# Moving the `v` loads and most output stores to the sync queue, with an fp32 staging buffer, DVE casts and a four-slot store ring

A Trainium2 kernel in Tile, reviewed for correctness before it was run.

## The reference

~~~python
import numpy as np
def setup_inputs():
    batch, n_heads, seq, head_dim = 8, 12, 1024, 64
    return {
        "attn_weights": np.random.randn(batch, n_heads, seq, seq).astype(np.float32),
        "v": np.random.randn(batch, n_heads, seq, head_dim).astype(np.float32),
    }
def reference(attn_weights: np.ndarray, v: np.ndarray) -> np.ndarray:
    return np.einsum('bhqs,bhsd->bhqd', attn_weights, v).astype(np.float32)
import numpy as _np_drawn
_drawn = setup_inputs
def setup_inputs():
    _np_drawn.random.seed(5946337)
    return _drawn()
~~~

## The kernel before

This version passed the check below.

~~~python
from contextlib import ExitStack
import concourse.bass as bass
import concourse.tile as tile
from concourse import bass_utils, mybir
from concourse.bass import ds, ts
from concourse._compat import with_exitstack
@with_exitstack
def kernel_body(
    ctx: ExitStack,
    tc: tile.TileContext,
    attn_weights: bass.AP,
    v: bass.AP,
    out: bass.AP,
):
    nc = tc.nc
    fp32 = mybir.dt.float32
    bf16 = mybir.dt.bfloat16
    PE, DVE, ACT = (getattr(mybir.EngineType, x) for x in ("PE", "DVE", "Activation"))
    B, H, Q, S = attn_weights.shape
    D = v.shape[-1]
    NH = B * H
    P = 128
    VH = 4
    VP = P // VH
    G = Q // VP // 2
    GH = G // 2
    HP = P // 2
    KW = S // (2 * P)
    SB = S // P
    VB = S // VP // SB
    NV = NH // VH
    NU = 2 * NV
    HELD_FROM = NV - 8
    BY_SYNC = NV - 4
    LOOPED = HELD_FROM
    NO = 8 + 2
    SMALL_AT = (33,)
    HALVED = NU - 2
    def slot(q):
        return q % 4 if q < LOOPED + 2 else q - LOOPED + 2
    attn_q = attn_weights.rearrange("b (hq four) (p r) s -> (b hq) (four p) (r s)", four=VH, p=VP)
    out_q = out.rearrange("b (hq four) (p r) d -> (b hq) (four p) (r d)", four=VH, p=VP)
    out_2 = out.rearrange("b h q d -> (b h) q d").rearrange(
        "(hq two four) (p r) d -> hq (four p) two (r d)", two=2, four=VH, p=VP
    )
    v_2 = v.rearrange("b h q d -> (b h) q d").rearrange(
        "(hq two four) (p r) d -> hq (four p) two (r d)", two=2, four=VH, p=VP
    )
    def on_dve(g):
        return g % 8 in (0, 2, 4, 5, 7)
    def count_of(g):
        return sum(on_dve(x) == on_dve(g) for x in range(g + 1))
    PER_DVE = sum(on_dve(g) for g in range(G))
    PER_ACT = G - PER_DVE
    with tc.tile_critical(no_gpsimd_drain=True):
        sem = tc.alloc_semaphore
        sb = lambda name, shape, dt: nc.alloc_sbuf_tensor(name, shape, dt).ap()
        ident = sb("ident", [P, P], fp32)
        spread = sb("spread", [P, VB, P], bf16)
        abf = [sb(f"abf{i}", [P, G, S], bf16) for i in range(2)]
        at = sb("at", [P, G, KW, P, 2], bf16)
        vr = sb("vr", [P, 2, VB, SB * D], bf16)
        vbf = sb("vbf", [P, SB, VH, D], bf16)
        ot = sb("ot", [P, GH, P], fp32)
        osb = sb("osb", [P, NO, 2 * G, D], fp32)
        v32 = osb[:, ds(NO - 2, 2)].rearrange("p n r d -> p (n r d)")
        small = sb("small", [16, 2, 16, 16], fp32)
        bank = [nc.alloc_psum_tensor(f"bank{i}", [P, 512], fp32).ap() for i in range(8)]
        pt = [b.rearrange("p (k j) -> p k j", k=KW) for b in bank[:4]]
        po = bank[4:6]
        px = bank[6:8]
        s_abf = [sem(f"s_abf{i}") for i in range(2)]
        s_second = {n: sem(f"s_second{n}") for n in range(HALVED, NU)}
        s_v0, s_v = sem("s_v0"), sem("s_v")
        s_osb = [sem(f"s_osb{i}") for i in range(2)]
        s_held, s_end, s_small = sem("s_held"), sem("s_end"), sem("s_small")
        s_t = {True: sem("s_t_dve"), False: sem("s_t_act")}
        s_sp = [sem("s_sp_dve"), sem("s_sp_act")]
        s_m = [sem("s_m_dve"), sem("s_m_act")]
        s_back = sem("s_back")
        s_cp = [sem(f"s_cp{g}") for g in range(G - 4)]
        s_last = [sem("s_last_dve"), sem("s_last_act")]
        s_ot = [sem(f"s_ot{h}") for h in range(2)]
        s_vbf = [sem(f"s_vbf{h}") for h in range(2)]
        s_out, s_fin = sem("s_out"), [sem("s_fin0"), sem("s_fin1")]
        s_memset, s_const, s_vr = sem("s_memset"), sem("s_const"), sem("s_vr")
        s_half, s_free = sem("s_half"), sem("s_free")
        pe = nc.tensor
        def transpose_g(a, g, n):
            if g >= 4:
                pe.wait_ge(s_cp[g - 4], n)
            words = a[:, g].bitcast(fp32).rearrange("p (c k) -> p k c", k=KW)
            for k in range(KW):
                last = pe.matmul(
                    out=pt[g % 4][:, k],
                    lhsT=words[:, k],
                    rhs=ident,
                    is_transpose=True,
                    start=(k == 0),
                    stop=(k == KW - 1),
                )
            last.then_inc(s_t[on_dve(g)])
        def spread_v(two, banks):
            for h, ps in enumerate(banks):
                rows = ds(h * VP, VP)
                for b in range(VB):
                    last = pe.matmul(
                        out=ps,
                        lhsT=spread[rows, b],
                        rhs=vr[rows, two, b],
                        start=(b == 0),
                        stop=(b == VB - 1),
                    )
                last.then_inc(s_sp[h % 2])
        def transpose_back(parts=((0, 4, px[0]), (4, 4, px[1]))):
            for j0, jn, ps in parts:
                for j in range(jn):
                    last = pe.matmul(
                        out=ps[:, ds(j * P, P)],
                        lhsT=ot[:, j0 + j],
                        rhs=ident,
                        is_transpose=True,
                        start=(j == 0),
                        stop=(j == jn - 1),
                    )
                last.then_inc(s_back)
        def multiply(outs, h, half):
            n = 0
            for kw in range(KW):
                for par in range(2):
                    last = pe.matmul(
                        out=outs,
                        lhsT=vbf[:, 2 * kw + par, h],
                        rhs=at[:, ds(half * GH, GH), kw, ds(h * VP, VP), par],
                        start=(n == 0),
                        stop=(n == SB - 1),
                    )
                    n += 1
            return last
        def wait_both(s, n):
            for x in s:
                pe.wait_ge(x, n)
        def pe_unit(i, n, loaded, it):
            pe.wait_ge(*loaded)
            for g in range(G):
                if g == GH:
                    pe.wait_ge(s_half, n)
                transpose_g(abf[i], g, n)
            wait_both(s_ot, n)
            if i == 0:
                pe.wait_ge(s_vr, it)
                odd = pe.snap((it - 1) % 2)
                with pe.If(odd > 0):
                    spread_v(1, po + px)
                with pe.Else():
                    spread_v(0, po + px)
                wait_both(s_vbf, it * 2)
            transpose_back()
            wait_both(s_last, n)
            for hp in range(2):
                for h in range(2):
                    for half in range(2):
                        outs = po[hp][ds(half * D, D), ds(h * GH * VP, GH * VP)]
                        last = multiply(outs, 2 * hp + h, half)
                last.then_inc(s_m[hp])
        pe.wait_ge(s_const, 1 + VH)
        with nc.Fori(1, NV + 1, 1, engines=(PE,)) as it:
            loaded = pe.snap(it * 16)
            second = pe.snap(it * 2)
            first = pe.snap(second - 1)
            pe_unit(0, first, (s_abf[0], loaded), it)
            pe_unit(1, second, (s_abf[1], loaded), it)
        wait_both(s_ot, NU + 1)
        transpose_back()
        def engine(dve):
            eng = nc.vector if dve else nc.scalar
            copy = nc.vector.tensor_copy if dve else nc.scalar.copy
            per = PER_DVE if dve else PER_ACT
            e = 0 if dve else 1
            def spread_copy(h, ps, count):
                eng.wait_ge(s_sp[e], count)
                copy(
                    out=vbf[:, :, h], in_=ps.rearrange("p (k d) -> p k d", k=SB)
                ).then_inc(s_vbf[e])
            def back_copy(rows, j0, jn, ps, count):
                eng.wait_ge(s_back, count)
                return copy(
                    out=rows.rearrange("p (half j) d -> p j half d", half=2)[:, ds(j0, jn)],
                    in_=ps[:, ds(0, jn * P)].rearrange("p (j half d) -> p j half d", half=2, d=D),
                )
            def rows_of(n):
                return osb[:, slot(n // 2), ds(n % 2 * G, G)]
            def back_copies(rows, count, free=None):
                if free is not None:
                    eng.wait_ge(s_free, free)
                for k in range(2):
                    last = back_copy(rows, 4 * k, 4, px[k], count + k + 1)
                last.then_inc(s_out)
            def copy_g(g, count):
                eng.wait_ge(s_t[dve], count)
                ins = copy(
                    out=at[:, g].rearrange("c k j two -> c (k j two)"),
                    in_=bank[g % 4].bitcast(bf16),
                )
                if g < G - 4:
                    ins.then_inc(s_cp[g])
                elif g == (G - 1 if dve else G - 2):
                    ins.then_inc(s_last[e])
            def product(count):
                eng.wait_ge(s_m[e], count)
                copy(
                    out=ot.rearrange("c j (h p) -> c h j p", h=VH)[:, ds(2 * e, 2)],
                    in_=po[e].rearrange("c (h j p) -> c h j p", h=2, j=GH),
                ).then_inc(s_ot[e])
            mine = [g for g in range(G) if on_dve(g) == dve]
            def unit(n, base, rows, free):
                of_t, of_sp, of_back, of_m = base
                for g in mine:
                    copy_g(g, of_t + (n * per + count_of(g)))
                if n % 2 == 0:
                    spread_copy(e, po[e], of_sp + (n + 1))
                    spread_copy(2 + e, px[e], of_sp + (n + 2))
                if not dve:
                    back_copies(rows, of_back + 2 * n, free)
                product(of_m + (n + 1))
            un, iters = (2, NV) if dve else (8, LOOPED // 4)
            with nc.Fori(1, iters + 1, 1, engines=(DVE if dve else ACT,)) as it:
                base = [eng.snap(it * (un * k) - un * k) for k in (per, 1, 2, 1)]
                of_free = None if dve else eng.snap(it * 2 - 1)
                for n in range(un):
                    rows = osb[:, (n - 1) // 2 % 4, ds((n - 1) % 2 * G, G)]
                    free = of_free + n // 4 if n in (1, 5) and not dve else None
                    unit(n, base, rows, free)
            for n in range(un * iters, NU):
                free = LOOPED // 2 + 1 if n == un * iters + 1 else None
                unit(n, (0, 0, 0, 0), rows_of(n - 1), free)
            k = 1 - e
            back_copy(rows_of(NU - 1), 4 * k, 4, px[k], 2 * NU + k + 1).then_inc(s_fin[k])
        nc.vector.memset(ident, 0.0).then_inc(s_memset)
        nc.vector.memset(spread, 0.0).then_inc(s_memset)
        for h in range(2):
            nc.vector.memset(ot[:, :, ds(h * HP, HP)], 0.0).then_inc(s_ot[h])
        nc.vector.wait_ge(s_v0, 16 * 4)
        nc.vector.tensor_copy(out=vr.rearrange("p two b x -> p (two b x)"), in_=v32).then_inc(s_vr, 2)
        engine(True)
        engine(False)
        pool = nc.gpsimd
        def load_attn(n):
            pieces = [(0, G)] if n < HALVED else [(0, GH), (GH, GH)]
            for g0, gn in pieces:
                pool.dma_start(
                    out=abf[n % 2][:, ds(g0, gn)].rearrange("p g s -> p (g s)"),
                    in_=attn_q[n // 2][:, ds((n % 2 * G + g0) * S, gn * S)],
                ).then_inc(s_abf[n % 2] if g0 == 0 else s_second[n], 16)
        def load_v(iv):
            pool.dma_start(
                out=vr.rearrange("p two b x -> p two (b x)"), in_=v_2[iv]
            ).then_inc(s_v, 16)
        def store(q, fours, eng, done):
            eng.wait_ge(s_out, 2 * (q + fours) + 1)
            at_slot = osb[:, ds(slot(q), fours)].rearrange("p n r d -> p n (r d)")
            eng.dma_start(
                out=out_2[q // 2] if fours == 2 else out_q[q],
                in_=at_slot if fours == 2 else at_slot[:, 0],
                **({"single_packet": True} if eng is pool else {}),
            ).then_inc(done, 16)
        def store_2(q):
            store(q, 2, pool, s_osb[q // 2 % 2] if q < HELD_FROM else s_held)
        load_attn(0)
        load_attn(1)
        pool.wait_ge(s_memset, 2)
        pool.affine_select(
            out=ident,
            in_=ident,
            compare_op=mybir.AluOpType.not_equal,
            fill=1.0,
            base=0,
            pattern=[[-1, P]],
            channel_multiplier=1,
        ).then_inc(s_const)
        for h in range(VH):
            pool.wait_ge(s_const, h + 1)
            pool.affine_select(
                out=spread[ds(h * VP, VP)],
                in_=spread[ds(h * VP, VP)],
                compare_op=mybir.AluOpType.not_equal,
                fill=1.0,
                base=0,
                pattern=[[1, VB], [-1, P]],
                channel_multiplier=VB,
            ).then_inc(s_const)
        for n in range(NU - 2):
            q, i = n // 2, n % 2
            if i == 0 and q % 2 == 1 and q + 1 < NV:
                for s in s_sp:
                    pool.wait_ge(s, 2 * q + 2)
                load_v((q + 1) // 2)
            pool.wait_ge(s_t[True], (n + 1) * PER_DVE)
            load_attn(n + 2)
            if i == 0 and q % 2 == 0 and 0 < q <= HELD_FROM:
                store_2(q - 2)
        for q in range(HELD_FROM, BY_SYNC, 2):
            store_2(q)
        pool.drain()
        v32_2 = v32.rearrange("p (two x) -> p two x", two=2)
        for two, p0, pn in ((0, 0, P), (1, 0, 96), (1, 96, 22), (1, 118, 10)):
            nc.sync.dma_start(
                out=v32_2[ds(p0, pn), two], in_=v_2[0][ds(p0, pn), two]
            ).then_inc(s_v0, 16)
        nc.sync.sem_inc(s_free, 2)
        nc.sync.wait_ge(s_const, 1 + VH)
        for n in range(-2, NU - 2):
            if n + 2 < HALVED:
                nc.sync.wait_ge(s_abf[n % 2], 16 * ((n + 2) // 2 + 1))
            else:
                nc.sync.wait_ge(s_second[n + 2], 16)
            nc.sync.sem_inc(s_half)
            if n in SMALL_AT:
                for k in range(1, 16):
                    nc.sync.dma_start(
                        out=small[0:k, SMALL_AT.index(n), k, 0 : k + 1], in_=ident[0:k, 0 : k + 1]
                    ).then_inc(s_small, 16)
            if n >= 0 and n % 2 == 0:
                q = n // 2
                if q % 2 == 1 and q + 1 < NV:
                    nc.sync.wait_ge(s_v, 16 * ((q + 1) // 2))
                    nc.sync.sem_inc(s_vr, 2)
                if q % 2 == 1 and 1 < q <= HELD_FROM:
                    nc.sync.wait_ge(s_osb[(q - 3) // 2 % 2], 16 * ((q - 3) // 4 + 1))
                    nc.sync.sem_inc(s_free)
        store(NV - 4, 2, nc.sync, s_end)
        store(NV - 2, 1, nc.sync, s_end)
        rows = osb[:, slot(NV - 1)].rearrange("p (u half j) d -> p u half j d", u=2, half=2)
        outs = out_q[NV - 1].rearrange("p (u half j d) -> p u half j d", u=2, half=2, j=GH)
        nc.sync.wait_ge(s_out, NU)
        nc.sync.dma_start(out=outs[:, 0], in_=rows[:, 0]).then_inc(s_end, 16)
        for k in range(2):
            nc.sync.wait_ge(s_fin[k], 1)
            js = ds(4 * k, 4)
            nc.sync.dma_start(out=outs[:, 1, :, js], in_=rows[:, 1, :, js]).then_inc(s_end, 16)
        for k in range(2):
            nc.sync.wait_ge(s_osb[k], 16 * (HELD_FROM // 4))
        nc.sync.wait_ge(s_held, 16 * (BY_SYNC - HELD_FROM) // 2)
        nc.sync.wait_ge(s_end, 16 * 5)
        nc.sync.wait_ge(s_small, 16 * 15 * len(SMALL_AT))
_INS = ['attn_weights', 'v']
_OUTS = [((8, 12, 1024, 64), 'float32')]
def kernel(**inputs):
    import numpy as _np
    import concourse.bacc as _bacc
    import concourse.tile as _tile
    from concourse import mybir as _mybir
    from concourse.bass_utils import run_bass_kernel_spmd as _run
    nc = _bacc.Bacc("TRN2", target_bir_lowering=False, num_devices=1)
    arrays, args = {}, []
    for name in _INS:
        a = _np.ascontiguousarray(inputs[name])
        if a.dtype.kind in "iu":
            a = a.astype(_np.int64)
        arrays[f"in_{name}_dram"] = a
        args.append(nc.dram_tensor(f"in_{name}_dram", a.shape, _mybir.dt.from_np(a.dtype), kind="ExternalInput").ap())
    for i, (shape, dtype) in enumerate(_OUTS):
        dt = _mybir.dt.from_np(_np.dtype(dtype))
        args.append(nc.dram_tensor(f"out_{i}_dram", shape, dt, kind="ExternalOutput").ap())
    with _tile.TileContext(nc) as tc:
        kernel_body(tc, *args)
    r = _run(nc, [arrays], core_ids=[0])
    got = tuple(r.results[0][f"out_{i}_dram"] for i in range(len(_OUTS)))
    return got[0]
~~~

## The change

The change takes the `v` loads and the looped output stores off the GpSimd queue, so that queue mostly streams attention weights. `v` now arrives as fp32 through the sync queue into two halves of `v32`, and DVE casts each half into `vr` two head groups ahead of use. Each looped head group's output is stored on its own from a ring of four `osb` slots, with one semaphore per slot. The first half of `v` is cast as soon as it lands, so the first spread can start early.

~~~diff
--- before.py
+++ after.py
@@ -32,21 +32,20 @@
     NU = 2 * NV
     HELD_FROM = NV - 8
     BY_SYNC = NV - 4
     LOOPED = HELD_FROM
+    RING = 4
     NO = 8 + 2
-    SMALL_AT = (33,)
+    SMALL_AT = (HELD_FROM,)
     HALVED = NU - 2
     def slot(q):
         return q % 4 if q < LOOPED + 2 else q - LOOPED + 2
     attn_q = attn_weights.rearrange("b (hq four) (p r) s -> (b hq) (four p) (r s)", four=VH, p=VP)
     out_q = out.rearrange("b (hq four) (p r) d -> (b hq) (four p) (r d)", four=VH, p=VP)
     out_2 = out.rearrange("b h q d -> (b h) q d").rearrange(
         "(hq two four) (p r) d -> hq (four p) two (r d)", two=2, four=VH, p=VP
     )
-    v_2 = v.rearrange("b h q d -> (b h) q d").rearrange(
-        "(hq two four) (p r) d -> hq (four p) two (r d)", two=2, four=VH, p=VP
-    )
+    v_q = v.rearrange("b (hq four) (p r) d -> (b hq) (four p) (r d)", four=VH, p=VP)
     def on_dve(g):
         return g % 8 in (0, 2, 4, 5, 7)
     def count_of(g):
         return sum(on_dve(x) == on_dve(g) for x in range(g + 1))
@@ -62,18 +61,18 @@
         vr = sb("vr", [P, 2, VB, SB * D], bf16)
         vbf = sb("vbf", [P, SB, VH, D], bf16)
         ot = sb("ot", [P, GH, P], fp32)
         osb = sb("osb", [P, NO, 2 * G, D], fp32)
-        v32 = osb[:, ds(NO - 2, 2)].rearrange("p n r d -> p (n r d)")
+        v32 = osb[:, ds(NO - 2, 2)].rearrange("p n r d -> p n (r d)")
         small = sb("small", [16, 2, 16, 16], fp32)
         bank = [nc.alloc_psum_tensor(f"bank{i}", [P, 512], fp32).ap() for i in range(8)]
         pt = [b.rearrange("p (k j) -> p k j", k=KW) for b in bank[:4]]
         po = bank[4:6]
         px = bank[6:8]
         s_abf = [sem(f"s_abf{i}") for i in range(2)]
         s_second = {n: sem(f"s_second{n}") for n in range(HALVED, NU)}
-        s_v0, s_v = sem("s_v0"), sem("s_v")
-        s_osb = [sem(f"s_osb{i}") for i in range(2)]
+        s_v0, s_v = sem("s_v0"), [sem(f"s_v_half{i}") for i in range(2)]
+        s_osb = [sem(f"s_osb{i}") for i in range(RING)]
         s_held, s_end, s_small = sem("s_held"), sem("s_end"), sem("s_small")
         s_t = {True: sem("s_t_dve"), False: sem("s_t_act")}
         s_sp = [sem("s_sp_dve"), sem("s_sp_act")]
         s_m = [sem("s_m_dve"), sem("s_m_act")]
@@ -212,37 +211,47 @@
                     out=ot.rearrange("c j (h p) -> c h j p", h=VH)[:, ds(2 * e, 2)],
                     in_=po[e].rearrange("c (h j p) -> c h j p", h=2, j=GH),
                 ).then_inc(s_ot[e])
             mine = [g for g in range(G) if on_dve(g) == dve]
-            def unit(n, base, rows, free):
+            def cast_v(two):
+                return nc.vector.tensor_copy(
+                    out=vr[:, two].rearrange("p b x -> p (b x)"), in_=v32[:, two]
+                ).then_inc(s_vr)
+            def unit(n, base, rows, free, of_v=None):
                 of_t, of_sp, of_back, of_m = base
                 for g in mine:
                     copy_g(g, of_t + (n * per + count_of(g)))
                 if n % 2 == 0:
                     spread_copy(e, po[e], of_sp + (n + 1))
                     spread_copy(2 + e, px[e], of_sp + (n + 2))
                 if not dve:
                     back_copies(rows, of_back + 2 * n, free)
+                if of_v is not None and n % 2 == 1:
+                    eng.wait_ge(s_v[n // 2], of_v)
+                    cast_v(n // 2)
                 product(of_m + (n + 1))
-            un, iters = (2, NV) if dve else (8, LOOPED // 4)
+            if dve:
+                for two, count in ((0, 1), (1, 4)):
+                    nc.vector.wait_ge(s_v0, 16 * count)
+                    cast_v(two)
+            un, iters = (4, NV // 2 - 1) if dve else (2 * RING, LOOPED // RING)
             with nc.Fori(1, iters + 1, 1, engines=(DVE if dve else ACT,)) as it:
                 base = [eng.snap(it * (un * k) - un * k) for k in (per, 1, 2, 1)]
-                of_free = None if dve else eng.snap(it * 2 - 1)
+                of_free = None if dve else eng.snap(it * RING - (RING - 1))
+                of_v = eng.snap(it * 16) if dve else None
                 for n in range(un):
                     rows = osb[:, (n - 1) // 2 % 4, ds((n - 1) % 2 * G, G)]
-                    free = of_free + n // 4 if n in (1, 5) and not dve else None
-                    unit(n, base, rows, free)
+                    free = of_free + n // 2 if n % 2 == 1 and not dve else None
+                    unit(n, base, rows, free, of_v)
             for n in range(un * iters, NU):
-                free = LOOPED // 2 + 1 if n == un * iters + 1 else None
+                free = n // 2 + 1 if n in (2 * LOOPED + 1, 2 * LOOPED + 3) else None
                 unit(n, (0, 0, 0, 0), rows_of(n - 1), free)
             k = 1 - e
             back_copy(rows_of(NU - 1), 4 * k, 4, px[k], 2 * NU + k + 1).then_inc(s_fin[k])
         nc.vector.memset(ident, 0.0).then_inc(s_memset)
         nc.vector.memset(spread, 0.0).then_inc(s_memset)
         for h in range(2):
             nc.vector.memset(ot[:, :, ds(h * HP, HP)], 0.0).then_inc(s_ot[h])
-        nc.vector.wait_ge(s_v0, 16 * 4)
-        nc.vector.tensor_copy(out=vr.rearrange("p two b x -> p (two b x)"), in_=v32).then_inc(s_vr, 2)
         engine(True)
         engine(False)
         pool = nc.gpsimd
         def load_attn(n):
@@ -251,22 +260,16 @@
                 pool.dma_start(
                     out=abf[n % 2][:, ds(g0, gn)].rearrange("p g s -> p (g s)"),
                     in_=attn_q[n // 2][:, ds((n % 2 * G + g0) * S, gn * S)],
                 ).then_inc(s_abf[n % 2] if g0 == 0 else s_second[n], 16)
-        def load_v(iv):
-            pool.dma_start(
-                out=vr.rearrange("p two b x -> p two (b x)"), in_=v_2[iv]
-            ).then_inc(s_v, 16)
         def store(q, fours, eng, done):
             eng.wait_ge(s_out, 2 * (q + fours) + 1)
             at_slot = osb[:, ds(slot(q), fours)].rearrange("p n r d -> p n (r d)")
             eng.dma_start(
                 out=out_2[q // 2] if fours == 2 else out_q[q],
                 in_=at_slot if fours == 2 else at_slot[:, 0],
                 **({"single_packet": True} if eng is pool else {}),
             ).then_inc(done, 16)
-        def store_2(q):
-            store(q, 2, pool, s_osb[q // 2 % 2] if q < HELD_FROM else s_held)
         load_attn(0)
         load_attn(1)
         pool.wait_ge(s_memset, 2)
         pool.affine_select(
@@ -289,46 +292,41 @@
                 pattern=[[1, VB], [-1, P]],
                 channel_multiplier=VB,
             ).then_inc(s_const)
         for n in range(NU - 2):
-            q, i = n // 2, n % 2
-            if i == 0 and q % 2 == 1 and q + 1 < NV:
-                for s in s_sp:
-                    pool.wait_ge(s, 2 * q + 2)
-                load_v((q + 1) // 2)
             pool.wait_ge(s_t[True], (n + 1) * PER_DVE)
             load_attn(n + 2)
-            if i == 0 and q % 2 == 0 and 0 < q <= HELD_FROM:
-                store_2(q - 2)
         for q in range(HELD_FROM, BY_SYNC, 2):
-            store_2(q)
+            store(q, 2, pool, s_held)
         pool.drain()
-        v32_2 = v32.rearrange("p (two x) -> p two x", two=2)
         for two, p0, pn in ((0, 0, P), (1, 0, 96), (1, 96, 22), (1, 118, 10)):
-            nc.sync.dma_start(
-                out=v32_2[ds(p0, pn), two], in_=v_2[0][ds(p0, pn), two]
-            ).then_inc(s_v0, 16)
-        nc.sync.sem_inc(s_free, 2)
+            nc.sync.dma_start(out=v32[ds(p0, pn), two], in_=v_q[two][ds(p0, pn)]).then_inc(
+                s_v0, 16
+            )
+        nc.sync.sem_inc(s_half, HALVED)
+        nc.sync.sem_inc(s_free, RING)
         nc.sync.wait_ge(s_const, 1 + VH)
-        for n in range(-2, NU - 2):
-            if n + 2 < HALVED:
-                nc.sync.wait_ge(s_abf[n % 2], 16 * ((n + 2) // 2 + 1))
-            else:
-                nc.sync.wait_ge(s_second[n + 2], 16)
-            nc.sync.sem_inc(s_half)
-            if n in SMALL_AT:
+        def load_v(q):
+            nc.sync.wait_ge(s_vr, q - 1)
+            nc.sync.dma_start(out=v32[:, q % 2], in_=v_q[q]).then_inc(s_v[q % 2], 16)
+        load_v(2)
+        load_v(3)
+        for q in range(BY_SYNC):
+            if q + 4 < NV:
+                load_v(q + 4)
+            if q < HELD_FROM:
+                store(q, 1, nc.sync, s_osb[q % RING])
+            if 0 <= q - 2 < HELD_FROM + 2 - RING:
+                nc.sync.wait_ge(s_osb[(q - 2) % RING], 16 * ((q - 2) // RING + 1))
+                nc.sync.sem_inc(s_free)
+            if q in SMALL_AT:
                 for k in range(1, 16):
                     nc.sync.dma_start(
-                        out=small[0:k, SMALL_AT.index(n), k, 0 : k + 1], in_=ident[0:k, 0 : k + 1]
+                        out=small[0:k, SMALL_AT.index(q), k, 0 : k + 1], in_=ident[0:k, 0 : k + 1]
                     ).then_inc(s_small, 16)
-            if n >= 0 and n % 2 == 0:
-                q = n // 2
-                if q % 2 == 1 and q + 1 < NV:
-                    nc.sync.wait_ge(s_v, 16 * ((q + 1) // 2))
-                    nc.sync.sem_inc(s_vr, 2)
-                if q % 2 == 1 and 1 < q <= HELD_FROM:
-                    nc.sync.wait_ge(s_osb[(q - 3) // 2 % 2], 16 * ((q - 3) // 4 + 1))
-                    nc.sync.sem_inc(s_free)
+        for n in range(HALVED, NU):
+            nc.sync.wait_ge(s_second[n], 16)
+            nc.sync.sem_inc(s_half)
         store(NV - 4, 2, nc.sync, s_end)
         store(NV - 2, 1, nc.sync, s_end)
         rows = osb[:, slot(NV - 1)].rearrange("p (u half j) d -> p u half j d", u=2, half=2)
         outs = out_q[NV - 1].rearrange("p (u half j d) -> p u half j d", u=2, half=2, j=GH)
@@ -337,10 +335,10 @@
         for k in range(2):
             nc.sync.wait_ge(s_fin[k], 1)
             js = ds(4 * k, 4)
             nc.sync.dma_start(out=outs[:, 1, :, js], in_=rows[:, 1, :, js]).then_inc(s_end, 16)
-        for k in range(2):
-            nc.sync.wait_ge(s_osb[k], 16 * (HELD_FROM // 4))
+        for k in range(RING):
+            nc.sync.wait_ge(s_osb[k], 16 * (HELD_FROM // RING))
         nc.sync.wait_ge(s_held, 16 * (BY_SYNC - HELD_FROM) // 2)
         nc.sync.wait_ge(s_end, 16 * 5)
         nc.sync.wait_ge(s_small, 16 * 15 * len(SMALL_AT))
 _INS = ['attn_weights', 'v']
~~~

## The check

The check is the build for the chip, then a run in the instruction-level simulator with its race detector on. The run must end, and the outputs must be finite and agree with the reference within bounds. The ways it can end:

A. it passes
B. a data race: two accesses to the same memory (SBUF, PSUM or DRAM) that nothing orders, a PSUM bank conflict among them
C. a semaphore race: a wait that different increments can meet, or an increment or clear that is not ordered with a wait and can change what the wait sees
D. deadlock or hang: instructions wait on each other for ever, whether the build finds the cycle, the simulator stops, or the run times out
E. NaN or inf turns up in an output or on the way
F. wrong values: finite, but they differ from the reference by more than the check allows
G. a read of memory that was never written or still holds another tile's data, or an access out of bounds
H. the build refuses the kernel: no space, an operand or instruction that the hardware rules do not allow, or a check of the builder such as low-precision accumulation
I. the chip stops the program with an error

## The review, before the run

With the shapes given, NV=24, NU=48, HELD_FROM=LOOPED=16, BY_SYNC=20, HALVED=46 and RING=4.

**Initial `v` load, `s_v0` (least trusted).** Sync issues four DMAs back to back: `v32[:, 0]` on 128 partitions, then `v32[:, 1]` in pieces of 96, 22 and 10 partitions. All four carry `then_inc(s_v0, 16)`, and no wait separates them. The old kernel waited for all of them with `wait_ge(s_v0, 16 * 4)`. The new one loops `for two, count in ((0, 1), (1, 4))`, so DVE's first wait is 16 while up to 64 can arrive.

Nothing ties that 16 to the first DMA. The Trainium skill's page "DMA: Bandwidth & Descriptors" says that completion is not FIFO per issuing engine. It also says that two DMAs in flight on one semaphore can fill each other's count. It adds that a HWDGE transfer on k engines has its remaining 16 − k increments written at once. The 22- and 10-partition pieces would use k=11 and k=10, which gives 5 + 6 = 11 early increments.

`cast_v(0)` can therefore start while `v32[:, 0]` is still landing. `load_v(2)`, gated by the resulting `s_vr`, could then overwrite the same half. Every other DMA wait in the file either has one transfer outstanding on its semaphore or waits for the full total.

**Steady `v` loads.** `load_v(q)` waits `s_vr >= q - 1`, so cast q−2 has read that half. The cast in DVE's odd unit of group q loads group q+2 and waits `s_v[n // 2] >= it * 16`. The two semaphores each have one DMA outstanding. There are 2 + 22 casts, so `s_vr` ends at 24, and PE needs `it` up to 24. Safe.

**`vr` overwrite.** Cast q+2 comes after unit 2q+1's `copy_g` waits on `s_t`. PE raises those after `spread_v` of q and after `wait_both(s_vbf, it * 2)`. That also covers h=3, which DVE does not wait for directly. Safe.

**Staging aliases slots 8 and 9.** The last casts are in DVE units 41 and 43. ACT first writes slot 8 in unit 45 and slot 9 in unit 47. The path runs through DVE's `product`, `s_ot`, PE's `transpose_back` and `s_back`. Safe.

**Output ring.** ACT at group q waits `s_free >= q + 1`. Sync seeds 4 and adds one per confirmed store, 14 in all, ending at 18. The tail waits of 17 and 18 (n=33, 35) cover groups 16 and 17 in slots 0 and 1. Store q+4 is issued after the wait on store q at index q+2, so each `s_osb` has one transfer in flight. The final wait is 64, from four stores each. Safe.

**`s_half`.** The early `sem_inc(s_half, HALVED)` satisfies n up to 46, whose whole load `s_abf` already covers. Waits 47 and 48 still follow `s_second`. Safe.

**Deadlock.** Sync index j needs DVE unit 2j+1 and ACT unit 2j+2. The load DVE needs in unit 2j+1 was issued at index j−2, or before the loop. ACT's slot release for group j also came at index j−2. No cycle found.

**Shapes and layout.** `v_q` matches `vr`: 32×64 = 4×512 = 2048 columns. The HWDGE loads are fp32 to fp32. Dropping `v32_2` relies on `v32` keeping `n` as an axis. With a view flattened to 4096 columns, `v32[:, two]` would be one column against 2048 and the build would refuse it. The per-slot stores use the `out_q` form already used for group 22.

**Tail, small DMAs and numerics.** `s_held` expects 32 from two stores. `s_small` expects 240 from 15 DMAs. Every group still reaches bf16 through one cast.

The doubt that no line closes is the partial wait on `s_v0`.

A 0.20, B 0.08, C 0.54, D 0.02, E 0.01, F 0.01, G 0.02, H 0.11, I 0.01

Forecast: C

## The result

The version failed with a semaphore race.

~~~text
SemaphoreRace: DVE (I-437) waits for semaphore $104 s_v0 >= 16, which can be met by SP (I-1503) (incremented it to 16) and also by SP (I-1506) (incremented it to 64): on hardware the wait may pass after either.
~~~

## The repair

A later version passed the same check. Against the failing version:

~~~diff
--- before.py
+++ after.py
@@ -70,7 +70,7 @@
         px = bank[6:8]
         s_abf = [sem(f"s_abf{i}") for i in range(2)]
         s_second = {n: sem(f"s_second{n}") for n in range(HALVED, NU)}
-        s_v0, s_v = sem("s_v0"), [sem(f"s_v_half{i}") for i in range(2)]
+        s_v0, s_v = [sem(f"s_v0_{i}") for i in range(2)], [sem(f"s_v_{i}") for i in range(2)]
         s_osb = [sem(f"s_osb{i}") for i in range(RING)]
         s_held, s_end, s_small = sem("s_held"), sem("s_end"), sem("s_small")
         s_t = {True: sem("s_t_dve"), False: sem("s_t_act")}
@@ -230,8 +230,8 @@
                     cast_v(n // 2)
                 product(of_m + (n + 1))
             if dve:
-                for two, count in ((0, 1), (1, 4)):
-                    nc.vector.wait_ge(s_v0, 16 * count)
+                for two, count in ((0, 1), (1, 3)):
+                    nc.vector.wait_ge(s_v0[two], 16 * count)
                     cast_v(two)
             un, iters = (4, NV // 2 - 1) if dve else (2 * RING, LOOPED // RING)
             with nc.Fori(1, iters + 1, 1, engines=(DVE if dve else ACT,)) as it:
@@ -300,7 +300,7 @@
         pool.drain()
         for two, p0, pn in ((0, 0, P), (1, 0, 96), (1, 96, 22), (1, 118, 10)):
             nc.sync.dma_start(out=v32[ds(p0, pn), two], in_=v_q[two][ds(p0, pn)]).then_inc(
-                s_v0, 16
+                s_v0[two], 16
             )
         nc.sync.sem_inc(s_half, HALVED)
         nc.sync.sem_inc(s_free, RING)
~~~

## Why

**The fault.** The sync queue issues the initial `v` load as four DMAs from one loop:

`for two, p0, pn in ((0, 0, P), (1, 0, 96), (1, 96, 22), (1, 118, 10)):`

In the failing version each one ends in `.then_inc(s_v0, 16)`, and sync does not wait between them. Only the first writes half 0 of `v32`. The other three write half 1.

The DVE side splits its consumption in two on that one semaphore:

`for two, count in ((0, 1), (1, 4)):` with `nc.vector.wait_ge(s_v0, 16 * count)`.

The first trip waits for 16, then runs `cast_v(0)`, which reads half 0. It needs that 16 to come from the first DMA, but a semaphore holds only a count.

**The message.** In issue order the four completions take `s_v0` to 16, 32, 48 and 64. The tool names I-1503 as the one that took it to 16 and I-1506 as the one that took it to 64. Those values are the first and the last of the four. Only the first loop trip waits for 16, so I-437 is the wait before `cast_v(0)`. All four DMAs may be in flight together, so the increment of a half-1 piece can also meet the wait.

The second trip's wait for 64 is sound. It asks for the full total, which is reached only when all four have completed. The version before the change had only that form, `nc.vector.wait_ge(s_v0, 16 * 4)`. The split into a partial and a full wait brought the fault in.

**What would follow from an early pass.** `cast_v(0)` could read `v32[:, 0]` before it has landed, and its `.then_inc(s_vr)` then releases two others. PE's first `pe.wait_ge(s_vr, it)` passes and spreads those values. `load_v(2)`, gated by `nc.sync.wait_ge(s_vr, q - 1)`, may write the same half again. No run above shows wrong values: this run ended on the semaphore check.

**The repair.** Three edits form the cure:

- `s_v0` becomes a list of two semaphores.
- The DMAs increment `s_v0[two]`.
- DVE waits on `s_v0[two]`.

Half 0 then has a semaphore that one DMA alone increments, so 16 means that this transfer is complete. Half 1 has three DMAs on its own semaphore, and the wait asks for all 48. The change from `(1, 4)` to `(1, 3)` follows from the split: only three DMAs reach `s_v0[1]`, and a wait for 64 would never be met.

This is a real cure, because each wait is now tied to exactly the transfers whose data it guards. The rename of the steady-state semaphores from `s_v_half{i}` to `s_v_{i}` changes only names and plays no part.

A single wait for 64 before both casts would also remove the ambiguity and give up the early first cast (not run).

**Not settled.** The evidence does not say why the tool picked the fourth DMA as its example instead of the second or third. It also does not say whether a data race would have been reported next.

## On a chip

Harm on a chip is possible: the Trainium skill's page "DMA: Bandwidth & Descriptors" reports, for two in-flight DMAs sharing a semaphore, waits that passed early on trn2 and left stale data to be read. By its rule for choosing engines, if the 22- and 10-partition pieces keep those sizes as their slowest dimension, they use 11 and 10 engines and post 5 + 6 = 11 increments without waiting for any data, so five more engine completions would release `cast_v(0)`. This kernel was not run on a chip, so how often it would happen is not shown.

## The review in hindsight

The review named the fault, the lines and the letter. The decisive step was comparing the first wait with everything that can reach the semaphore: "DVE's first wait is 16 while up to 64 can arrive", followed by "Nothing ties that 16 to the first DMA." It also set the new partial wait against the old `wait_ge(s_v0, 16 * 4)`, which isolates what the change brought in.

Its sweep of the other semaphores holds up. The repair touches only `s_v0`, apart from names, and the result passes. That supports its verdicts on `s_v`, `s_osb`, `s_free`, `s_half`, `s_held` and the rest.

One doubt could have been closed from the printed diff. On shapes it wrote that dropping `v32_2` "relies on `v32` keeping `n` as an axis". The added `v32` line, with `"p n r d -> p n (r d)"`, does keep it. The review left the point as a condition and put 0.11 on H. The passing repair shows that this doubt was not a fault of the version that ran.

## What to carry to other kernels

When a change replaces one full wait on a semaphore with a partial wait followed by a full one, list every DMA that may be in flight on that semaphore at the partial wait. If more than one is, and no wait for the counted transfers holds back the others, the partial count does not say which transfer has landed, even when all were issued in order from one queue. Give each separately consumed buffer its own semaphore, and set each wait to the full total of the transfers that feed it. If the buffer is loaded again, also check that the next load cannot start before that wait has passed. When splitting a semaphore, recount the totals: here the second wait had to go from four DMAs to three.
